# A change to a kernel

A Trainium2 kernel in Tile. Each change is traced through the code before it is run; then its result is given, and at the end why.

## The inputs

From the reference program:

~~~python
D_MODEL = 1024
BATCH = 1
SEQ = 1024
DEPTH = 2
CHUNK = 64
N_LEFT_CHUNKS = 8
BAND = (N_LEFT_CHUNKS + 1) * CHUNK
HEAD_DIM = 64
N_HEADS_A = 8
N_HEADS_B = 8
A_W = N_HEADS_A * HEAD_DIM
B_W = N_HEADS_B * HEAD_DIM
MIX_W = A_W + B_W
REL_CLIP = 256
Q_BLOCK = 128
LRU_WIDTH = D_MODEL
LRU_BLOCKS = 4
LRU_BLOCK_W = LRU_WIDTH // LRU_BLOCKS
CONV_WIDTH = 4
LRU_C = 8.0
D_FF = -(-(8 * D_MODEL) // (3 * 256)) * 256
RMS_EPS = 1e-6
N_ATTN_LAYERS = (DEPTH + 1) // 2
N_REC_LAYERS = DEPTH // 2
kernel_name = "hybrid_chunked_sb_rglru_trunk"
_drawn_inputs = setup_inputs
def setup_inputs(seed: int = 0) -> dict:
    key = jax.random.key(seed)
    ks = jax.random.split(key, 24)
    f32 = jnp.float32
    def nrm(k, shape, fan_in):
        return jax.random.normal(k, shape, f32) * (fan_in ** -0.5)
    def gain(k, shape):
        return 1.0 + 0.05 * jax.random.normal(k, shape, f32)
    u = jax.random.uniform(ks[12], (N_REC_LAYERS, LRU_WIDTH), f32, 0.9, 0.999)
    base = u ** (1.0 / LRU_C)
    lam = jnp.log(base) - jnp.log1p(-base)
    return {
        'x': jax.random.normal(ks[0], (BATCH, SEQ, D_MODEL), f32),
        'attn_w_in': nrm(ks[1], (N_ATTN_LAYERS, D_MODEL, 3 * MIX_W), D_MODEL),
        'attn_rel_bias': 0.2 * jax.random.normal(ks[2], (N_ATTN_LAYERS, N_HEADS_A, 2 * REL_CLIP + 1), f32),
        'attn_w_out': nrm(ks[3], (N_ATTN_LAYERS, MIX_W, D_MODEL), MIX_W),
        'rg_w_in': nrm(ks[4], (N_REC_LAYERS, D_MODEL, 2 * LRU_WIDTH), D_MODEL),
        'rg_conv_w': nrm(ks[5], (N_REC_LAYERS, CONV_WIDTH, 1, LRU_WIDTH), CONV_WIDTH),
        'rg_conv_b': 0.01 * jax.random.normal(ks[6], (N_REC_LAYERS, LRU_WIDTH), f32),
        'rg_w_a': nrm(ks[7], (N_REC_LAYERS, LRU_BLOCKS, LRU_BLOCK_W, LRU_BLOCK_W), LRU_BLOCK_W),
        'rg_b_a': 0.01 * jax.random.normal(ks[8], (N_REC_LAYERS, LRU_BLOCKS, LRU_BLOCK_W), f32),
        'rg_w_i': nrm(ks[9], (N_REC_LAYERS, LRU_BLOCKS, LRU_BLOCK_W, LRU_BLOCK_W), LRU_BLOCK_W),
        'rg_b_i': 0.01 * jax.random.normal(ks[10], (N_REC_LAYERS, LRU_BLOCKS, LRU_BLOCK_W), f32),
        'rg_lambda': lam,
        'rg_w_out': nrm(ks[11], (N_REC_LAYERS, LRU_WIDTH, D_MODEL), LRU_WIDTH),
        'norm_mix_pre': gain(ks[13], (DEPTH, D_MODEL)),
        'norm_mix_post': gain(ks[14], (DEPTH, D_MODEL)),
        'norm_ffn_pre': gain(ks[15], (DEPTH, D_MODEL)),
        'norm_ffn_post': gain(ks[16], (DEPTH, D_MODEL)),
        'ffn_w_gate': nrm(ks[17], (DEPTH, D_MODEL, D_FF), D_MODEL),
        'ffn_w_up': nrm(ks[18], (DEPTH, D_MODEL, D_FF), D_MODEL),
        'ffn_w_down': nrm(ks[19], (DEPTH, D_FF, D_MODEL), D_FF),
    }
def setup_inputs(seed=0):
    import zlib
    import numpy as np
    out = dict(_drawn_inputs(seed))
    spreads = {}
    factors = {'rg_b_a': 50.485, 'rg_b_i': 28.122}
    for name, (base, spread) in spreads.items():
        noise = np.random.default_rng([zlib.crc32(name.encode()), seed]).standard_normal(out[name].shape)
        drawn = base * np.exp(spread * noise) if base else spread * noise
        out[name] = __import__('jax').numpy.asarray(drawn.astype(out[name].dtype))
    for name, factor in factors.items():
        out[name] = (out[name] * factor).astype(out[name].dtype)
    return out
~~~

## The kernel

This version passes the check below. Parts that the changes do not touch are left out, as marked.

~~~python
from contextlib import ExitStack, contextmanager, nullcontext
import concourse.bass as bass
import concourse.tile as tile
from concourse import mybir
from concourse.masks import make_identity
from concourse._compat import with_exitstack
F32 = mybir.dt.float32
F32R = mybir.dt.float32r
BF16 = mybir.dt.bfloat16
AF = mybir.ActivationFunctionType
ALU = mybir.AluOpType
PSUM = bass.MemoryType.PSUM
P = 128
S = 1024
D = 1024
KT = D // P
HALF = 512
NT = S // P
FF = 2816
# ... lines 20 to 25 stand in the diff
    r, a = t
    o = [2 * a * P + k * P + 64 * r for k in range(2)]
    return [(slice(64 * k, 64 * k + 64), x[o[k]:o[k] + 64, :]) for k in range(2)]
class HiddenT:
    def __init__(self, trunk, pool):
        self.nc = trunk.nc
        self.half = [tuple(pool.tile([P, KT, HALF], F32R, tag="hT", bufs=4, name=trunk.uid("hT"))
                           for _ in range(2)) for _ in range(2)]
    def take(self, t, pst, scratch, pool):
        nc = self.nc
        if isinstance(t, tuple):
            r, a = t
            hh, hl = (h.rearrange("p k (a t r i) -> p k a t r i", a=2, t=2, r=2)[:, :, a % 2, :, r, :]
                      for h in self.half[a // 2])
            pst = [ps.rearrange("p a (t i) -> p a t i", t=2) for ps in pst]
        else:
            tok = slice((t % 4) * P, (t % 4) * P + P)
            hh, hl = (h[:, :, tok] for h in self.half[t // 4])
        for q, ps in enumerate(pst):
            hi = hh[:, 4 * q:4 * q + 4]
            self.last = nc.scalar.copy(hi, ps).ins
            nc.vector.tensor_tensor(hl[:, 4 * q:4 * q + 4], ps, hi.bitcast(F32), op=ALU.subtract)
class HiddenS:
    GROUPS = ((0, 2), (2, 1), (3, 4))
    def __init__(self, trunk, pool, tf=("tf", 1)):
        self.nc, self.uid, self.tf = trunk.nc, trunk.uid, tf
        self.g = [[pool.tile([P, n, 4, 512], F32R, tag=f"b{i}{z}", name=trunk.uid("hS"))
                   for z in range(2)] for i, (_, n) in enumerate(self.GROUPS)]
    def op(self, i, z, kt, cols):
        for (i0, n), g in zip(self.GROUPS, self.g):
            if i0 <= i < i0 + n:
                return g[z][:, i - i0, kt, cols]
    def take(self, t, pst, scratch, pool):
        nc = self.nc
        hf = scratch.rearrange("p (q a b) -> p q a b", q=2, a=4)
        for q, ps in enumerate(pst):
            nc.scalar.copy(hf[:, q], ps)
        lo, hi = slice(0, 64), slice(64, P)
        b11, b12, b21, b22 = hf[:, 0, :, lo], hf[:, 0, :, hi], hf[:, 1, :, lo], hf[:, 1, :, hi]
        tf = pool.tile([P, 4, 4, 64], F32, tag=self.tf[0], bufs=self.tf[1], name=self.uid("tf"))
        sub = lambda o, x, y: nc.vector.tensor_tensor(o, x, y, op=ALU.subtract)
        sub(tf[:, 0], b12, b11)
        sub(tf[:, 2], b22, b12)
        sub(tf[:, 1], b22, tf[:, 0])
        sub(tf[:, 3], b21, tf[:, 1])
        cols = slice(64 * t, 64 * t + 64)
# ... lines 72 to 77 stand in the diff
        nc = self.nc
        self.const = ctx.enter_context(tc.tile_pool(name="const", bufs=1))
        self.main = ctx.enter_context(tc.tile_pool(name="main", bufs=1))
        self.dram = ctx.enter_context(
            tc.tile_pool(name="dram", bufs=1, space=bass.MemoryType.DRAM))
        c = self.const
        self.ident = c.tile([P, P], F32, name="ident")
        make_identity(nc, self.ident)
        self.neghalf = c.tile([P, 1], F32, name="neghalf")
        nc.vector.memset(self.neghalf, -0.5)
        self.zero = c.tile([P, 1], F32, name="zero")
# ... lines 89 to 94 left out
    def pool(self, name, side="left"):
        with self.tc.tile_pool(name=name, bufs=1, side=side, reuse_waits="tile") as p:
            yield p
    def uid(self, s):
        self.n += 1
        return f"{s}{self.n}"
    def split(self, src, a, b, gain=None):
        nc, m = self.nc, self.main
        raw = m.tile([P, 1024], F32, tag="raw", bufs=3, name=self.uid("raw"))
        nc.sync.dma_start(raw.rearrange("p (a b) -> p a b", a=a), src)
        if gain is not None:
            v = raw.rearrange("p (a b) -> p a b", a=a)
            nc.vector.tensor_tensor(v, v, gain.rearrange("p (a o) -> p a o", o=1).to_broadcast([P, a, b]),
                                    op=ALU.mult)
        hi = m.tile([P, 1024], F32R, tag="w", bufs=8, name=self.uid("whi"))
        lo = m.tile([P, 1024], F32R, tag="w", bufs=8, name=self.uid("wlo"))
        nc.scalar.copy(hi, raw)
        nc.vector.tensor_tensor(lo, raw, hi.bitcast(F32), op=ALU.subtract)
        return (hi.rearrange("p (a b) -> p a b", a=a),
                lo.rearrange("p (a b) -> p a b", a=a))
# ... lines 115 to 118 left out
        for kt in range(KT):
# ... lines 120 to 122 left out
    def rstd(self, pool, parts, junk):
        nc = self.nc
        rs = pool.tile([P, 1], F32, tag="rs", bufs=4, name=self.uid("rs"))
        ss = [pool.tile([P, 1], F32, tag="ss", bufs=4, name=self.uid("ss")) for _ in parts]
        for p, o in zip(parts, ss):
            nc.scalar.activation(junk, p, AF.Square, accum_out=o)
        if len(parts) == 2:
            nc.gpsimd.tensor_tensor(ss[0], ss[0], ss[1], op=ALU.add)
        nc.gpsimd.tensor_scalar(rs, ss[0], 1.0 / D, EPS, op0=ALU.mult, op1=ALU.add)
        nc.gpsimd.tensor_tensor(rs, rs, self.neghalf, op=ALU.pow)
        return rs
    def gain(self, pool, tag, vec, bufs=1):
# ... lines 135 to 137 left out
    def load(self, dst, src):
        if self.mark is None:
            return self.nc.sync.dma_start(dst, src)
        with self.tc.issue_after(self.mark):
            return self.nc.sync.dma_start(dst, src)
    def pre_norm(self, pool, x, h, g, sink, t, psum):
        nc = self.nc
        rs = self.rstd(pool, [x], h)
        if g is None:
            nc.scalar.activation(h, x, AF.Copy, scale=rs)
        else:
            nc.vector.scalar_tensor_tensor(h, x, rs, g, op0=ALU.mult, op1=ALU.mult)
        pst = []
        for q in range(2):
            ps = psum()
            for j in range(4):
                kt = 4 * q + j
                nc.tensor.transpose(ps[:, j * P:(j + 1) * P], h[:, kt * P:(kt + 1) * P], self.ident)
            pst.append(ps.rearrange("p (a b) -> p a b", a=4))
        sink.take(t, pst, h, pool)
    def post_norm(self, ms, mg, x_src, x_dst, t, gpost, sink, pool):
        nc = self.nc
        x = pool.tile([P, D], F32, tag="nx", bufs=2, name=self.uid("x"))
        for d, s in rows(t, x_src):
            self.load(x[d, :], s)
        junk = pool.tile([P, D // len(ms)], BF16, tag="junk", bufs=1, name=self.uid("junk"))
        if mg is ms[0][1]:
            rs = self.rstd(pool, [m for _, m in ms], junk)
        for c, m in ms:
            nc.vector.tensor_tensor(mg[:, c], m, gpost[:, c], op=ALU.mult)
        if mg is not ms[0][1]:
            rs = self.rstd(pool, [m for _, m in ms], junk)
        nc.vector.scalar_tensor_tensor(x, mg, rs, x, op0=ALU.mult, op1=ALU.add)
        for k, (d, s) in enumerate(rows(t, x_dst)):
# ... lines 172 to 191 stand in the diff
        tt(a11, a22, a11, op=ALU.subtract)
        split("S2", a11)
        split("S3", a21)
        split("S1", a22)
        tt(a12, a12, a11, op=ALU.subtract)
        split("S4", a12)
        return q
    def product(self, ps, a, hS, i, cols, first, last):
        for kt in range(4):
            bh, bl = hS.op(i, 0, kt, cols), hS.op(i, 1, kt, cols)
# ... lines 202 to 262 stand in the diff
                        nc.sync.dma_start(qk[g][i], o[i])
                    return
                for p, vt in zip((2 * (g - 8), 2 * (g - 8) + 1), o):
                    if p >= 4:
                        nc.vector.tensor_copy(vl[:, p - 4, :], vt[:, P - 1::P])
                        d = st("vd")
                        nc.vector.tensor_tensor(d[:, 1:S], vt[:, 0:S - 1], vt[:, 1:S], op=ALU.subtract)
                        nc.scalar.activation(d[:, 0:1], vt[:, 0:1], AF.Copy, scale=-1.0)
                        vt = d
                    n = st("vn")
                    for b in range(2):
                        ps = self.psum_t()
                        for j in range(4):
                            t = 4 * b + j
                            nc.tensor.transpose(ps[:, j * P:(j + 1) * P], vt[:, t * P:(t + 1) * P], self.ident)
# ... lines 278 to 313 stand in the diff
                    return main.tile([P, S], F32, tag="raw", bufs=3, name=self.uid(name))
                return ap.tile([P, S], F32, tag="qkv", bufs=6, name=self.uid(name))
            q, k, v = tile("q"), tile("k"), tile("v")
            nc.sync.dma_start(q, qk[p][0])
            nc.sync.dma_start(k, qk[p][1])
            nc.sync.dma_start(v, vn[p])
            bias = [None, None]
            if p < 4:
                for h in range(2):
                    b = ap.tile([P, 640], F32, tag="bias", bufs=4, name=self.uid("bias"))
                    nc.sync.dma_start(b, bias_t[2 * p + h])
                    nc.gpsimd.tensor_scalar(b, b, -1.0, 1.0, op0=ALU.mult, op1=ALU.mult)
                    nc.gpsimd.memset(b[0:64, 576:640], BIG)
                    nc.gpsimd.memset(b[64:P, 0:64], BIG)
                    bias[h] = b
# ... lines 329 to 432 stand in the diff
        def act(kt, t0, n, pool, bufs, tag="act"):
            a = pool.tile([P, 384], F32, tag=tag, bufs=bufs, name=self.uid("act"))[:, :n * P]
            nc.sync.dma_start(a, aT[kt][:, t0 * P:(t0 + n) * P])
            return a
        def matmuls(ps, passes, first, last):
            for n in range(2):
                for i, (x, y) in enumerate(passes):
                    nc.tensor.matmul(ps[n], x, y[:, n, :], start=first and i == 0,
                                     stop=last and i == len(passes) - 1)
        def norm(t, ps):
            mg = ap.tile([P, D], F32, tag="mg", bufs=3, name=self.uid("mg"))
            ms = [(slice(i * 512, (i + 1) * 512), p) for i, p in enumerate(ps)]
            self.post_norm(ms, mg, x_src, x_dst, t, gpost, sink, ap)
        gpost = None
        for t0 in (0, 3):
            pst = [[self.psum() for _ in range(2)] for _ in range(3)]
            for kt in kts:
                pool, bufs = (self.apool, 1) if t0 == 0 and kt == kts[0] else (ap, 3)
                a = act(kt, t0, 3, pool, bufs)
                wh, wl = self.split(wv[kt], 2, 512)
                ah, al = (pool.tile([P, 384], F32R, tag=n, bufs=bufs, name=self.uid(n)) for n in ("ah", "al"))
                nc.scalar.copy(ah, a)
                nc.vector.tensor_tensor(al, a, ah.bitcast(F32), op=ALU.subtract)
                for t in range(3):
                    tok = slice(t * P, (t + 1) * P)
                    matmuls(pst[t], [(ah[:, tok], wh), (ah[:, tok], wl), (al[:, tok], wh)],
                            kt == kts[0], kt == kts[-1])
            if gpost is None:
# ... lines 461 to 463 left out
        rows, acts = [], []
        for i, kt in enumerate(kts):
            raw = self.main.tile([P, 2, 512], F32, tag="w", bufs=8, name=self.uid("raw"))
# ... lines 467 to 474 left out
    def gate_up(self, ap, hS, wg, wu, gain, gO):
        nc = self.nc
        def load(w, j, tags, after=None):
            a = []
            for k in range(2):
                raw = self.main.tile([P, 4, 256], F32, tag="raw", bufs=3, name=self.uid("raw"))
                src = w[k * 512:(k + 1) * 512, j * 256:(j + 1) * 256].rearrange("(k p) c -> p k c", p=P)
# ... lines 482 to 486 left out
            a11, a21 = a[0][:, :, 0:P], a[0][:, :, P:256]
            a12, a22 = a[1][:, :, 0:P], a[1][:, :, P:256]
# ... lines 489 to 492 left out
            def split(n, src):
                t = q[n]
                self.last = nc.scalar.copy(t[:, 0], src).ins
                nc.vector.tensor_tensor(t[:, 1], src, t[:, 0].bitcast(F32), op=ALU.subtract)
# ... lines 497 to 509 left out
        def product(ps, a, i, cols):
            for kt in range(4):
                bh, bl = hS.op(i, 0, kt, cols), hS.op(i, 1, kt, cols)
                nc.tensor.matmul(ps, a[:, 0, kt, :], bh, start=kt == 0, stop=False)
                nc.tensor.matmul(ps, a[:, 0, kt, :], bl, start=False, stop=False)
                nc.tensor.matmul(ps, a[:, 1, kt, :], bh, start=False, stop=kt == 3)
            return ps
        tt = nc.vector.tensor_tensor
        def blocks():
            return [ap.tile([P, 512], F32, tag="c", bufs=11, name=self.uid("c")) for _ in range(4)]
        def strassen(c, q, cols):
            s1, u2, u3, c22 = c
            def new():
                return self.psum()[:, :cols.stop - cols.start]
# ... lines 524 to 533 left out
        full, early, late = slice(0, 512), slice(0, 256), slice(256, 512)
# ... lines 535 to 564 left out
        nc, io = self.nc, self.io
# ... lines 566 to 570 left out
        def split(pool, tag, bufs, src):
            t = pool.tile([P, 2, 512], F32R, tag=tag, bufs=bufs, name=self.uid("o"))
            nc.scalar.copy(t[:, 0], src)
            tt(t[:, 1], src, t[:, 0].bitcast(F32), op=ALU.subtract)
            return t
# ... lines 576 to 579 left out
        def product(operands, first=0):
            ps = [self.psum() for _ in range(4)]
            js = [*range(first, NP), *range(first)]
            for j in js:
                a, b = operands(j)
                for t in range(4):
                    tok = slice(t * P, (t + 1) * P)
                    matmuls(ps[t], (a[:, 0, tok], a[:, 1, tok]), b, j == js[0], j == js[-1])
            return ps
        main = self.main
# ... lines 590 to 599 left out
                def fetch(name, j, src=None):
                    r = main.tile([P, 2, 512], F32, tag="raw", bufs=3, name=self.uid("raw"))
                    self.mark = nc.sync.dma_start(r[:, 0], gO[name][j]).ins
                    if src is not None:
                        nc.sync.dma_start(r[:, 1], src)
                    return r[:, 0], r[:, 1]
# ... lines 606 to 652 left out
                    r = main.tile([P, 2, 512], F32, tag="raw", bufs=3, name=self.uid("raw"))
# ... lines 654 to 661 left out
                        r = main.tile([P, 2, 512], F32, tag="raw", bufs=3, name=self.uid("raw"))
# ... lines 663 to 680 left out
    def recurrent(self, ap, hT, yT):
        nc, io = self.nc, self.io
        w_in = io["rg_w_in"]
        ys = []
        cols = ap.tile([P, KT, 8], F32, name="cols")
# ... lines 686 to 692 left out
        nc.scalar.activation(e1, e1, AF.Exp, scale=-1.0)
        nc.scalar.activation(l1, e1, AF.Ln, bias=1.0)
# ... lines 695 to 699 left out
        psum = self.psum
# ... lines 701 to 705 left out
        self.last = None
        def tmp(z):
            return ap.tile([P, S], F32, tag="ri", bufs=5, name=self.uid("ri"))
        xcs = {}
        def xr(cs):
# ... lines 711 to 714 left out
            for half in range(2):
                for c in cs:
# ... lines 717 to 726 left out
                    nc.scalar.activation(xc[:, hs], ps, AF.Identity,
                                         scale=cols[:, c, 3:4], bias=cols[:, c, 4:5])
# ... lines 729 to 739 left out
        def gates(b):
            raw = self.split(io["rg_w_ai"][b].rearrange("z (k p) j -> p (z k) j", p=P), 4, 256)
            wh, wl = raw
            ri = {}
            for jt in range(2):
                c = 2 * b + jt
                js = slice(jt * P, (jt + 1) * P)
                for z in range(2):
                    o = tmp(z)
                    for half in range(2):
                        hs = slice(half * HALF, (half + 1) * HALF)
# ... lines 751 to 766 left out
            for jt in range(2):
# ... lines 768 to 774 left out
                nc.vector.tensor_tensor_scan(a2, a, i, 0.0, op0=ALU.mult, op1=ALU.add)
                ys.append(a2)
        def gp(c):
            w = w_load(c * P)
            for half in range(2):
                hs = slice(half * HALF, (half + 1) * HALF)
                ps = psum()
                self.proj_T(ps, w, slice(0, P), hT, half)
                t = ap.tile([P, 512], F32, tag="gt", bufs=1, name=self.uid("gt"))
                act(t, ps, AF.Gelu_apprx_tanh)
                nc.vector.tensor_tensor(ys[c][:, hs], ys[c][:, hs], t, op=ALU.mult)
# ... lines 786 to 792 left out
        xr([7])
        gp(0); gp(1)
        gates(3)
        for c in range(2, 8):
            gp(c)
    def run(self, out, stop=None):
        io, tc, nc, ctx = self.io, self.tc, self.nc, self.ctx
        x = io["x"]
        oT = [self.dram.tile([P, S], F32, name=f"oT{p}") for p in range(8)]
        yT = [self.dram.tile([P, S], F32, name=f"yT{c}") for c in range(KT)]
        xs = [self.dram.tile([S, D], F32, name=f"xs{i}") for i in range(3)] + [out]
# ... lines 804 to 818 stand in the diff
            gO["A12"] = self.dram.tile([P, NF // 2, 512], F32, name=f"gA12_{l}")
# ... lines 820 to 826 stand in the diff
            with pool("o0", "right") as ap:
                self.out_product(ap, oT,
                                 io["attn_w_out"], x, xs[0], io["norm_mix_post"][0],
                                 hS, [4, 5, 6, 7, 0, 1, 2, 3])
            if stop == 0:
                return
            gO = ffn(0, hS)
        with ExitStack() as c:
            sinks = []
            @contextmanager
            def sink():
                sinks.append(HiddenT(self, c.enter_context(pool("h1", "right"))))
# ... lines 839 to 844 left out
        with pool("s1") as sp:
            hS = HiddenS(self, sp)
            with pool("o2", "right") as ap:
                self.out_product(ap, yT,
                                 io["rg_w_out"], xs[1], xs[2], io["norm_mix_post"][1],
                                 hS, list(range(KT)))
            if stop == 2:
                return
            gO = ffn(1, hS)
        self.down(1, gO, xs[2], xs[3], nullcontext)
# ... lines 855 to 864 left out
    at = lambda c: np.arange(c, c + P)
    cols = [np.concatenate([at(128 * p), at(512 + 128 * p)]) for p in range(4)]
# ... lines 867 to 878 left out
def kernel(**inputs):
# ... lines 880 to 884 left out
    arrays, io = {}, {}
    for name, a in layout(inputs).items():
        arrays[f"in_{name}_dram"] = a
        io[name] = nc.dram_tensor(f"in_{name}_dram", a.shape, _mybir.dt.from_np(a.dtype), kind="ExternalInput").ap()
# ... lines 889 to 893 left out
~~~

## The check

Each version is built for the chip and then run in the instruction-level simulator with its race detector on. The run must end, and the outputs must be finite and agree with the reference within bounds. A version can fail by a data race, a semaphore race, a deadlock, NaN or inf, wrong values, a read of memory that it has not written, or a refusal by the build. The simulator fills memory that was never written with NaN and refuses most reads of bytes that still belong to an earlier tile. Tile gives a tile its slot at its first write; tiles of one tag take their slots in the order in which the code first writes them, while other ready work may be reordered; a deadlock over slots is found when the kernel is built.

## Change 1, to the kernel above

~~~diff
--- before.py
+++ after.py
@@ -20,6 +20,7 @@
 NF = FF // P
 EPS = 1e-6
 BIG = 1e30
+FULL = slice(0, 512)
 def rows(t, x):
     if not isinstance(t, tuple):
         return [(slice(0, P), x[t * P:(t + 1) * P, :])]
@@ -72,6 +73,45 @@
         for src, (h, l) in zip((hf[:, :, :, lo], hf[:, 1:2, :, hi], tf), self.g):
             self.last = nc.scalar.copy(h[:, :, :, cols], src).ins
             sub(l[:, :, :, cols], src, h[:, :, :, cols].bitcast(F32))
+class HiddenH:
+    op = HiddenS.op
+    GROUPS = HiddenS.GROUPS
+    def __init__(self, trunk, pool):
+        self.nc = trunk.nc
+        self.g = [[pool.tile([P, n, 4, 512], F32R, tag=f"b{i}{z}", name=trunk.uid("hS"))
+                   for z in range(2)] for i, (_, n) in enumerate(self.GROUPS)]
+        self.f = {}
+    def take(self, t, ps, new):
+        nc = self.nc
+        cols = slice((t % 4) * P, (t % 4) * P + P)
+        cast = nc.scalar.copy
+        view = lambda x: x.rearrange("p (q a b) -> p q a b", q=2, a=4)
+        def sub(o, x, y, eng=nc.vector):
+            eng.tensor_tensor(o, x, y, op=ALU.subtract)
+        if t < 4:
+            f = self.f[t] = view(new())
+            h, l = self.g[0]
+            for q in range(2):
+                hi = h[:, q, :, cols]
+                cast(hi, ps[q])
+                nc.vector.tensor_copy(f[:, q], ps[q])
+                sub(l[:, q, :, cols], ps[q], hi.bitcast(F32))
+            return
+        b12, b22 = ps
+        f, e = self.f[t - 4], view(new())
+        h, l = self.g[2]
+        cast(e[:, 1], b12)
+        sub(f[:, 0], b12, f[:, 0])
+        sub(e[:, 1], b22, e[:, 1])
+        sub(e[:, 0], b22, f[:, 0])
+        sub(f[:, 1], f[:, 1], e[:, 0], nc.gpsimd)
+        hi = self.g[1][0][:, 0, :, cols]
+        cast(hi, b22)
+        sub(self.g[1][1][:, 0, :, cols], b22, hi.bitcast(F32))
+        for src, i, eng in ((e, slice(1, 3), nc.vector), (f, slice(0, 4, 3), nc.gpsimd)):
+            hi = h[:, i, :, cols]
+            cast(hi, src)
+            sub(l[:, i, :, cols], src, hi.bitcast(F32), eng)
 class Trunk:
     def __init__(self, ctx, tc, io):
         self.ctx, self.tc, self.nc, self.io = ctx, tc, tc.nc, io
@@ -172,20 +212,23 @@
             (nc.scalar if k and sink is None else nc.sync).dma_start(s, x[d, :])
         if sink is not None:
             self.pre_norm(pool, x, mg, None, sink, t, self.psum_t)
-    def left_operands(self, raw, tags):
+    NAMES = ("A11", "A12", "S2", "S3", "S1", "S4", "A22")
+    def left_operands(self, raw, tags, q=None):
         nc = self.nc
         a11, a21 = raw[0][:, :, 0:P], raw[0][:, :, P:256]
         a12, a22 = raw[1][:, :, 0:P], raw[1][:, :, P:256]
-        q = {}
-        for name, (pool, tag, bufs) in zip(("A11", "A12", "S2", "S3", "S1", "S4", "A22"), tags):
+        there = q is not None
+        q = q or {}
+        for name, (pool, tag, bufs) in zip(self.NAMES[len(q):], tags):
             q[name] = pool.tile([P, 2, 4, P], F32R, tag=tag, bufs=bufs, name=self.uid("q"))
         def split(n, src):
             t = q[n]
             self.last = nc.scalar.copy(t[:, 0], src).ins
             nc.vector.tensor_tensor(t[:, 1], src, t[:, 0].bitcast(F32), op=ALU.subtract)
         tt = nc.vector.tensor_tensor
-        split("A11", a11)
-        split("A12", a12)
+        if not there:
+            split("A11", a11)
+            split("A12", a12)
         split("A22", a22)
         tt(a22, a21, a22, op=ALU.add)
         tt(a21, a11, a21, op=ALU.subtract)
@@ -202,61 +245,69 @@
             for n, (x, y) in enumerate(((a[:, 0, kt, :], bh), (a[:, 0, kt, :], bl), (a[:, 1, kt, :], bh))):
                 self.nc.tensor.matmul(ps, x, y, start=first and kt == 0 and n == 0,
                                       stop=kt == 3 and n == 2, skip_group_check=True)
-    def chain(self, pool, q, hS, cols, out, scale):
-        nc = self.nc
-        n = cols.stop - cols.start
-        stt = nc.vector.scalar_tensor_tensor
+    def head(self, pool, q, hS, out, scale):
+        nc = self.nc
+        x, z = self.psum(), self.psum()
+        self.product(x, q["A11"], hS, 0, FULL, True, False)
+        s1 = pool.tile([P, 512], F32, tag="s", bufs=3, name=self.uid("s"))
+        nc.scalar.activation(s1, x, AF.Copy, scale=scale)
+        self.product(z, q["A12"], hS, 1, FULL, True, True)
+        nc.vector.scalar_tensor_tensor(out[0], z, scale, s1, op0=ALU.mult, op1=ALU.add)
+        return x
+    def body(self, pool, q, hS, out, scale, x):
+        nc = self.nc
         def tmp():
-            return pool.tile([P, 512], F32, tag="s", bufs=3, name=self.uid("s"))[:, :n]
-        x, y, z = (self.psum()[:, :n] for _ in range(3))
-        view = lambda v: v.rearrange("p (t i) -> p t i", i=64)
-        self.product(x, q["A11"], hS, 0, cols, True, False)
-        s1 = tmp()
-        nc.scalar.activation(s1, x, AF.Copy, scale=scale)
-        self.flush()
-        self.product(z, q["A12"], hS, 1, cols, True, True)
-        stt(out[0], view(z), scale, view(s1), op0=ALU.mult, op1=ALU.add)
-        self.product(x, q["S2"], hS, 4, cols, False, False)
+            return pool.tile([P, 512], F32, tag="s", bufs=3, name=self.uid("s"))
+        self.product(x, q["S2"], hS, 4, FULL, False, False)
         u2 = tmp()
         nc.scalar.copy(u2, x)
-        self.product(y, q["S3"], hS, 5, cols, True, False)
-        self.product(x, q["S1"], hS, 3, cols, False, False)
+        y = self.psum()
+        self.product(y, q["S3"], hS, 5, FULL, True, False)
+        self.product(x, q["S1"], hS, 3, FULL, False, False)
         v = tmp()
         nc.scalar.copy(v, x)
-        nc.vector.tensor_tensor(out[3], view(y), view(v), op=ALU.add)
+        nc.vector.tensor_tensor(out[3], y, v, op=ALU.add)
         def rest():
-            self.product(x, q["S4"], hS, 2, cols, False, True)
-            nc.scalar.activation(out[1], view(x), AF.Copy, scale=scale)
-            self.product(y, q["A22"], hS, 6, cols, False, True)
-            nc.vector.tensor_tensor(out[2], view(y), view(u2), op=ALU.add)
+            self.product(x, q["S4"], hS, 2, FULL, False, True)
+            nc.scalar.activation(out[1], x, AF.Copy, scale=scale)
+            self.product(y, q["A22"], hS, 6, FULL, False, True)
+            nc.vector.tensor_tensor(out[2], y, u2, op=ALU.add)
         self.pending = rest
     def flush(self):
         if self.pending is not None:
             self.pending()
         self.pending = None
     def attention_in(self, x_src, w_in, qk, vn, vl, hp):
-        nc, tc = self.nc, self.tc
+        nc = self.nc
         with self.pool("atin") as ap:
             main = self.main
-            hS = HiddenS(self, hp, ("w2", 6))
-            tags = [(main, "w", 8), (ap, "w2", 6)]
-            mixed = [tags[i] for i in (0, 1, 0, 1, 0, 0, 1)]
-            def weights(g, tags=mixed):
-                raw = []
+            hS = HiddenH(self, hp)
+            w, w2 = (main, "w", 8), (ap, "w2", 6)
+            def raw(shape):
+                return main.tile(shape, F32, tag="raw", bufs=3, name=self.uid("raw"))
+            def first_two(g):
+                r = raw([P, 2, 4, P])
+                q = {}
+                for k, n in enumerate(self.NAMES[:2]):
+                    nc.sync.dma_start(r[:, k], w_in[g, k][:, :, 0:P])
+                    t = q[n] = main.tile([P, 2, 4, P], F32R, tag="w", bufs=8, name=self.uid("q"))
+                    nc.scalar.copy(t[:, 0], r[:, k])
+                    nc.vector.tensor_tensor(t[:, 1], r[:, k], t[:, 0].bitcast(F32), op=ALU.subtract)
+                return q
+            def weights(g, tags, q=None):
+                rs = []
                 for k in range(2):
-                    r = main.tile([P, 4, 256], F32, tag="raw", bufs=3, name=self.uid("raw"))
+                    r = raw([P, 4, 256])
                     nc.sync.dma_start(r, w_in[g, k])
-                    raw.append(r)
-                return self.left_operands(raw, tags)
+                    rs.append(r)
+                return self.left_operands(rs, tags, q)
             def st(name):
                 return ap.tile([P, S], F32, tag="st", bufs=5, name=self.uid(name))
-            def halves(t, cols):
-                v = t.rearrange("p (t r i) -> p t r i", t=NT, r=2)
-                t0, t1 = cols.start // 64, cols.stop // 64
-                return v[:, t0:t1, 0], v[:, t0:t1, 1]
-            def group(g, q, cols, o):
-                out = [*halves(o[0], cols), *halves(o[1], cols)]
-                self.chain(ap, q, hS, cols, out, -0.125 if g < 8 else 1.0)
+            def blocks():
+                o = [st("o"), st("o")]
+                return o, [o[i][:, c * 512:c * 512 + 512] for i in range(2) for c in range(2)]
+            def scale(g):
+                return -0.125 if g < 8 else 1.0
             def done(g, o):
                 if g < 8:
                     for i in range(2):
@@ -278,36 +329,60 @@
                         (nc.scalar.copy if b else nc.vector.tensor_copy)(n[:, b * 512:b * 512 + 512], ps)
                     nc.sync.dma_start(vn[p], n)
             order = [4, 10, 5, 6, 11, 7, 8, 0, 1, 9, 2, 3]
+            early = order[:2]
+            g = None
+            def new():
+                return ap.tile([P, D], F32, tag="w2", bufs=6, name=self.uid("f"))
             xt = []
             for t in range(NT):
                 x = st("x0")
                 nc.sync.dma_start(x, x_src[t * P:(t + 1) * P, :])
-                xt.append(x)
                 if t == 0:
                     g = self.gain(ap, "w2", self.io["norm_mix_pre"][0], 6)
-                    q0 = weights(order[0], tags[:1] * 7)
+                xt.append(x)
+            heads = {}
             for t, x in enumerate(xt):
-                h = ap.tile([P, D], F32, tag="w2", bufs=6, name=self.uid("h0"))
-                self.pre_norm(ap, x, h, g, hS, t, self.psum_t)
-            o = [[st("o"), st("o")] for _ in range(2)]
+                junk = ap.tile([P, D], BF16, tag="s", bufs=3, name=self.uid("junk"))
+                rs = self.rstd(ap, [x], junk)
+                nc.gpsimd.tensor_tensor(x, x, g, op=ALU.mult)
+                dg = ap.tile([P, P], F32, tag="dg", bufs=1, name=self.uid("dg"))
+                nc.vector.tensor_scalar(dg, self.ident, rs, None, op0=ALU.mult)
+                ps = []
+                for k in range(2):
+                    b = self.psum_t()
+                    for j in range(4):
+                        kt = 4 * k + j
+                        nc.tensor.matmul(b[:, j * P:(j + 1) * P], x[:, kt * P:(kt + 1) * P], dg,
+                                         start=True, stop=True)
+                    ps.append(b.rearrange("p (a b) -> p a b", a=4))
+                hS.take(t, ps, new)
+                if t in (0, 2):
+                    n = early[t // 2]
+                    heads[n] = first_two(n)
             self.pending = None
-            full, early, late = slice(0, 512), slice(0, 256), slice(256, 512)
-            group(order[0], q0, early, o[0])
-            q1 = weights(order[1])
-            group(order[1], q1, early, o[1])
-            group(order[0], q0, late, o[0])
-            group(order[1], q1, late, o[1])
-            done(order[0], o[0])
-            last = (order[1], o[1])
-            for g in order[2:]:
-                o = [st("o"), st("o")]
-                group(g, weights(g), full, o)
-                done(*last)
-                last = (g, o)
+            held = {}
+            for n in early:
+                o, out = blocks()
+                held[n] = heads[n], o, out, self.head(ap, heads[n], hS, out, scale(n))
+            last = None
+            for m, n in enumerate(order):
+                if n in held:
+                    q, o, out, x = held[n]
+                    weights(n, [w, w, w, w2, w] if m == 0 else [w2, w, w2, w2, w], q)
+                    self.flush()
+                else:
+                    o, out = blocks()
+                    q = weights(n, [w, w2, w, w2, w, w, w2])
+                    x = self.head(ap, q, hS, out, scale(n))
+                    self.flush()
+                if last is not None:
+                    done(*last)
+                self.body(ap, q, hS, out, scale(n), x)
+                last = (n, o)
             self.flush()
             done(*last)
-    def attention_core(self, qk, vn, vl, bias_t, o_dst, ap):
-        nc, main = self.nc, self.main
+    def attention_core(self, qk, vn, vl, bias_t, o_dst, ap, pp):
+        nc, main, tc = self.nc, self.main, self.tc
         def fetch(p, first):
             def tile(name):
                 if first:
@@ -329,104 +404,131 @@
             return q, k, v.rearrange("p (t c) -> p t c", t=NT), bias
         def span(p, i):
             return (max(0, i - 4) if p < 4 else 0), i + 1
-        def scores(p, io, i):
+        rows = [slice(0, 64), slice(64, P)]
+        self.run_of = None
+        def run(jobs):
+            after = self.run_of
+            with tc.issue_after(after) if after else nullcontext():
+                for job in jobs:
+                    self.run_of = job().ins
+        def scores(p, io, i, spare):
             q, k, v, bias = io
             k0, k1 = span(p, i)
             n = (k1 - k0) * P
-            n_c = 1 if n <= 512 else 2
-            w = n // n_c
-            rows = [slice(0, 64), slice(64, P)]
-            pr = [main.tile([P, 1024], F32, tag="w", bufs=8, name=self.uid("pr")) for _ in range(2)]
-            if p < 4:
-                mn = [[ap.tile([P, 1], F32, tag="mn", bufs=16, name=self.uid("mn")) for _ in range(n_c)]
-                      for _ in range(2)]
-                sm = [ap.tile([P, 1], F32, tag="sm", bufs=8, name=self.uid("sm")) for _ in range(2)]
-            for c in range(n_c):
-                ks = slice(k0 * P + c * w, k0 * P + c * w + w)
-                cs = slice(c * w, c * w + w)
-                sc = [self.psum()[:, :w] for _ in range(2)]
-                for h in range(2):
-                    nc.tensor.matmul(sc[h], q[rows[h], i * P:(i + 1) * P], k[rows[h], ks], start=True, stop=True)
-                for h in range(2):
-                    if p < 4:
-                        off = 640 - n + c * w
-                        nc.vector.tensor_tensor_reduce(
-                            pr[h][:, cs], sc[h], bias[h][:, off:off + w], 1.0, 3e38,
-                            op0=ALU.add, op1=ALU.min, accum_out=mn[h][c])
-                    else:
-                        nc.scalar.activation(pr[h][:, cs], sc[h], AF.Sigmoid)
+            pr = [ap.tile([P, 1024], F32, tag="pr", bufs=12, name=self.uid("pr")) if spare else
+                  main.tile([P, 1024], F32, tag="w", bufs=8, name=self.uid("pr")) for _ in range(2)]
+            sc = [pp.tile([P, 1024], F32, tag="sc", bufs=2, name=self.uid("sc")) for _ in range(2)]
+            def score(h, c):
+                e = min(c + 512, n)
+                return lambda: nc.tensor.matmul(sc[h][:, c:e], q[rows[h], i * P:(i + 1) * P],
+                                                k[rows[h], k0 * P + c:k0 * P + e], start=True, stop=True)
+            run([score(h, c) for c in range(0, n, 512) for h in range(2)])
             for h in range(2):
-                r = pr[h][:, :n]
+                r, c = pr[h][:, :n], sc[h][:, :n]
                 if p < 4:
-                    if n_c == 2:
-                        nc.vector.tensor_tensor(mn[h][0], mn[h][0], mn[h][1], op=ALU.min)
-                    nc.scalar.activation(r, r, AF.Exp, bias=mn[h][0], scale=-1.0, accum_out=sm[h])
-                    nc.vector.reciprocal(sm[h], sm[h])
-                    nc.gpsimd.tensor_scalar(r, r, sm[h], 1.0, op0=ALU.mult, op1=ALU.mult)
+                    mn, sm = (ap.tile([P, 1], F32, tag=t, bufs=12, name=self.uid(t)) for t in ("mn", "sm"))
+                    nc.vector.tensor_tensor_reduce(r, c, bias[h][:, 640 - n:640], 1.0, 3e38,
+                                                   op0=ALU.add, op1=ALU.min, accum_out=mn)
+                    nc.scalar.activation(r, r, AF.Exp, bias=mn, scale=-1.0, accum_out=sm)
+                    nc.vector.reciprocal(sm, sm)
+                    nc.gpsimd.tensor_scalar(r, r, sm, 1.0, op0=ALU.mult, op1=ALU.mult)
                 else:
+                    nc.scalar.activation(r, c, AF.Sigmoid)
                     nc.gpsimd.affine_select(r[:, n - P:n], r[:, n - P:n], pattern=[[-1, P]],
                                             compare_op=ALU.is_gt, fill=1.0, base=0, channel_multiplier=1)
                     nc.vector.tensor_tensor_scan(r[:, ::-1], r[:, ::-1], self.zero.to_broadcast([P, n]),
                                                  1.0, op0=ALU.mult, op1=ALU.add)
             return pr
-        turn = [0]
-        def mix(p, io, i0, pr, ob):
-            v = io[2]
+        def batches(p, i0):
             (a0, a1), (b0, b1) = span(p, i0), span(p, i0 + 1)
-            both = range(b0, a1)
+            banks = [[(i, kb, h) for h in range(2) for i in range(2)] for kb in range(b0, a1)]
             edges = [(0, kb) for kb in range(a0, b0)] + [(1, kb) for kb in range(a1, b1)]
-            batches = [[(i, kb, h) for h in range(2) for i in range(2)] for kb in both]
-            batches.append([(i, kb, h) for i, kb in edges for h in range(2)])
-            ops = self.psum()[:, :256]
-            for n, batch in enumerate(batches):
-                tr = self.psum_t()
-                pt = ap.tile([P, 512], F32, tag="pt", bufs=4, name=self.uid("pt"))
-                for j, (i, kb, h) in enumerate(batch):
-                    o = (kb - (a0, b0)[i]) * P
-                    nc.tensor.transpose(tr[:, j * P:(j + 1) * P], pr[i][h][:, o:o + P], self.ident)
-                w = len(batch) * P
-                turn[0] += 1
-                if p < 4 and turn[0] % 2:
-                    nc.vector.tensor_copy(pt[:, :w], tr[:, :w])
+            banks.append([(i, kb, h) for i, kb in edges for h in range(2)])
+            n = -(-len(banks) // 3)
+            cut = [len(banks) * k // n for k in range(n + 1)]
+            return [banks[a:b] for a, b in zip(cut, cut[1:])], len(banks) - 1
+        def turn(p, pr, i0, batch):
+            starts = span(p, i0)[0], span(p, i0 + 1)[0]
+            tr = pp.tile([P, 1536], F32, tag="tr", bufs=1, name=self.uid("tr"))
+            pt = ap.tile([P, 1536], F32, tag="pt", bufs=3, name=self.uid("pt"))
+            def job(b, j, i, kb, h):
+                o = (kb - starts[i]) * P
+                return lambda: nc.tensor.transpose(tr[:, b * 512 + j * P:b * 512 + j * P + P],
+                                                   pr[i][h][:, o:o + P], self.ident)
+            run([job(b, j, *blk) for b, bank in enumerate(batch) for j, blk in enumerate(bank)])
+            ends = [b * 512 + len(bank) * P for b, bank in enumerate(batch)]
+            if p >= 4 or len(batch) < 2:
+                cut = [(0, ends[min(1, len(ends) - 1)], nc.scalar.copy)]
+                if len(ends) == 3:
+                    cut.append((1024, ends[2], nc.scalar.copy))
+            else:
+                cut = [(0, 512, nc.vector.tensor_copy), (512, ends[-1], nc.scalar.copy)]
+            for a, b, copy in cut:
+                copy(pt[:, a:b], tr[:, a:b])
+            return pt
+        def values(p, v, ops, batch, pt, first, last):
+            jobs = []
+            for b, bank in enumerate(batch):
+                o = b * 512
+                if not (last and b == len(batch) - 1):
+                    jobs += [(bank[0][1], h, slice(0, 256), pt[:, o + h * 256:o + h * 256 + 256])
+                             for h in range(2)]
                 else:
-                    nc.scalar.copy(pt[:, :w], tr[:, :w])
-                if n < len(both):
-                    jobs = [(batch[0][1], h, slice(0, 256), pt[:, h * 256:h * 256 + 256]) for h in range(2)]
-                else:
-                    jobs = [(kb, h, slice(i * P, i * P + P), pt[:, j * P:j * P + P])
-                            for j, (i, kb, h) in enumerate(batch)]
-                for kb, h, cols, rhs in jobs:
-                    hs = slice(h * 64, h * 64 + 64)
-                    nc.tensor.matmul(ops[hs, cols], v[:, kb, hs], rhs, start=n == 0,
-                                     stop=n == len(batches) - 1, skip_group_check=True)
+                    jobs += [(kb, h, slice(i * P, i * P + P), pt[:, o + j * P:o + j * P + P])
+                             for j, (i, kb, h) in enumerate(bank)]
+            def job(n, kb, h, cols, rhs):
+                hs = rows[h]
+                return lambda: nc.tensor.matmul(ops[hs, cols], v[:, kb, hs], rhs, start=first and n < 2,
+                                                stop=last and n >= len(jobs) - 4, skip_group_check=True)
+            run([job(n, *j) for n, j in enumerate(jobs)])
+        steps = [(p, i0) for p in (4, 5, 6, 7, 0, 1, 2, 3) for i0 in range(0, NT, 2)]
+        ios = {4: fetch(4, True)}
+        pr = {}
+        def ahead(s, i):
+            if s >= len(steps):
+                return
+            p, i0 = steps[s]
+            if i0 == 0 and i == 0 and p != 4:
+                ios[p] = fetch(p, False)
+            pr.setdefault(s, []).append(scores(p, ios[p], i0 + i, s % 3 == 2 or s >= len(steps) - 3))
+        for s in range(2):
             for i in range(2):
-                o = ob[:, (i0 + i) * P % 512:(i0 + i) * P % 512 + P]
-                if p < 4:
-                    if i == 0:
-                        nc.scalar.copy(ob[:, i0 * P % 512:i0 * P % 512 + 256], ops)
-                else:
+                ahead(s, i)
+        waiting = None
+        ob = o_bank = None
+        def finish(p, i0, ops, ob):
+            if p < 4:
+                nc.scalar.copy(ob[:, i0 * P % 512:i0 * P % 512 + 256], ops)
+            else:
+                for i in range(2):
+                    o = ob[:, (i0 + i) * P % 512:(i0 + i) * P % 512 + P]
                     nc.scalar.activation(o, ops[:, i * P:i * P + P], AF.Identity,
                                          bias=vl[:, p - 4, i0 + i:i0 + i + 1])
             if i0 % 4 == 2:
                 nc.sync.dma_start(o_dst[p][:, (i0 // 4) * 512:(i0 // 4) * 512 + 512], ob)
-        seq = [4, 5, 6, 7, 0, 1, 2, 3]
-        ios = {4: fetch(4, True)}
-        held = None
-        for m, p in enumerate(seq):
-            for i0 in range(0, NT, 2):
-                pr = [scores(p, ios[p], i0 + i) for i in range(2)]
-                if held is not None:
-                    mix(*held)
-                if i0 == 0 and m < 7:
-                    ios[seq[m + 1]] = fetch(seq[m + 1], False)
-                if i0 % 4 == 0:
-                    ob = ap.tile([P, 512], F32, tag="ob", bufs=2, name=self.uid("ob"))
-                held = (p, ios[p], i0, pr, ob)
-        mix(*held)
+        for s, (p, i0) in enumerate(steps):
+            if i0 % 4 == 0:
+                ob = ap.tile([P, 512], F32, tag="ob", bufs=2, name=self.uid("ob"))
+                o_bank = pp.tile([P, 512], F32, tag="o", bufs=1, name=self.uid("pso"))
+            ops = o_bank[:, i0 * P % 512:i0 * P % 512 + 256]
+            bs, _ = batches(p, i0)
+            for b, batch in enumerate(bs):
+                pt = turn(p, pr[s], i0, batch)
+                if waiting is not None:
+                    waiting()
+                if b == 0:
+                    ahead(s + 2, 0)
+                if b == len(bs) - 1:
+                    ahead(s + 2, 1)
+                def waiting(b=b, batch=batch, pt=pt, p=p, i0=i0, ops=ops, ob=ob, n=len(bs)):
+                    values(p, ios[p][2], ops, batch, pt, b == 0, b == n - 1)
+                    if b == n - 1:
+                        finish(p, i0, ops, ob)
+        waiting()
     def psum(self):
-        return self.pp.tile([P, 512], F32, tag="mm", bufs=6, name=self.uid("ps"))
+        return self.pp.tile([P, 512], F32, tag="mm", bufs=self.banks[0], name=self.uid("ps"))
     def psum_t(self):
-        return self.pp.tile([P, 512], F32, tag="tr", bufs=2, name=self.uid("pst"))
+        return self.pp.tile([P, 512], F32, tag="tr", bufs=self.banks[1], name=self.uid("pst"))
     def out_product(self, ap, aT, w, x_src, x_dst, gpost_v, sink, kts):
         nc = self.nc
         wv = [w[kt * P:(kt + 1) * P, :].rearrange("p (a b) -> p a b", a=2) for kt in range(KT)]
@@ -804,15 +906,18 @@
         if stop is not None:
             xs[stop] = out
         pool = self.pool
-        self.pp = ctx.enter_context(tc.tile_pool(name="pp", bufs=1, space=PSUM, reuse_waits="tile"))
         ctx.enter_context(tc.tile_pool(name="edge", bufs=1, side="right")).tile([P, 16], F32, name="edge")
         qk = [[self.dram.tile([P, S], F32, name=f"qk{p}_{i}") for i in range(2)] for p in range(8)]
         vn = [self.dram.tile([P, S], F32, name=f"vn{p}") for p in range(8)]
         vl = self.const.tile([P, 4, NT], F32, name="vl")
-        with pool("h0", "right") as hp:
+        with pool("h0", "right") as hp, tc.tile_pool(name="pin", bufs=1, space=PSUM, reuse_waits="tile") as self.pp:
+            self.banks = 5, 3
             self.attention_in(x, io["attn_w_in"], qk, vn, vl, hp)
-        with pool("core", "right") as cp:
-            self.attention_core(qk, vn, vl, io["bias_t"], oT, cp)
+        self.apool = ctx.enter_context(tc.tile_pool(name="first", bufs=1, side="right", reuse_waits="tile"))
+        with pool("core", "right") as cp, tc.tile_pool(name="pcore", bufs=1, space=PSUM, reuse_waits="tile") as pc:
+            self.attention_core(qk, vn, vl, io["bias_t"], oT, cp, pc)
+        self.banks = 6, 2
+        self.pp = ctx.enter_context(tc.tile_pool(name="pp", bufs=1, space=PSUM, reuse_waits="tile"))
         def ffn(l, hS):
             gO = {n: [self.dram.tile([P, 512], F32, name=f"g{n}_{l}_{j}") for j in range(NF // 2)]
                   for n in ("A11", "S2", "S3", "S1", "A22", "S4")}
@@ -820,7 +925,6 @@
             with pool(f"f{l}") as ap:
                 self.gate_up(ap, hS, io["ffn_w_gate"][l], io["ffn_w_up"][l], self.gcol[:, l], gO)
             return gO
-        self.apool = ctx.enter_context(tc.tile_pool(name="first", bufs=1, side="right", reuse_waits="tile"))
         nc.sync.dma_start(self.gcol, io["gcol"])
         with pool("s0") as sp:
             hS = HiddenS(self, sp)
~~~

### Trace

1. Hunks in order.
- `FULL` is a new constant.
- `HiddenH` holds F32R groups of 2, 1 and 4 blocks, with features split by half and tokens split at 512.
- `left_operands` can accept A11 and A12 ready made.
- `chain` becomes `head` and `body`; PSUM tag `mm` holds x, y, z, and tag `s` (3) holds s1, u2, v.
- `attention_in` normalises by a matmul with `dg` (new tag, 1 buffer); tags `w`, `w2`, `st`, `raw` are reused.
- `attention_core` gets PSUM tags `sc` (2), `tr` (1), `o` (1), SBUF tags `pr` (12) and `pt` (3), and ordered PE runs.
- `psum` and `psum_t` read `self.banks`; `run` opens pools `pin`, `pcore`, then `pp`, and opens `first` earlier.

2. PSUM space. `pin` has 5 + 3 = 8 banks. `pcore`: `sc` is 4 KiB, so 2 x 2 banks; `tr` is 6 KiB, 3 banks; `o` is 1. That is 8. `pp` has 6 + 2. The first two pools close before the next opens, and `attention_core` calls neither `self.psum` nor `self.psum_t`. It fits.

3. SBUF during `attention_in` is near the limit, so in bytes per partition: hS 2 x 7 x 8192 = 114688; `w` 32768 and `raw` 12288; `st` 20480; `s` 6144; `w2` 24576; `dg` 512. The sum is 211456 against about 212,800 (about 208 KiB), leaving about 1,300. Printed small tiles: ident 512, `vl` 128, edge 64, two columns 64, `rs` and `ss` 256, in all 1024. About 300 remain for the left-out constants, `gcol` among them. Those lines are unseen. The change adds only `dg`, as the old `tf` shared `w2`. Likely to fit, not proved.

4. Does `HiddenH.take` form the old blocks? Old: T0 = b12-b11, T1 = b22-T0, T2 = b22-b12, T3 = b21-T1. For t=4, f holds b11, b21 of t=0. `sub(f[:, 0], b12, f[:, 0])` is T0; e[1] = b12, then b22-b12 = T2; e[0] = b22-f[0] = T1; f[1] = b21-e[0] = T3. e goes to `slice(1, 3)`, f to `slice(0, 4, 3)`, meaning 0 and 3. Group 1 gets b22. At t=7 cols are 384:512, so all are written.

5. Operand legality there: each Vector subtract has one PSUM input, as the Trainium skill requires. The `nc.gpsimd` subtracts take f, e[0] and a group tile, all SBUF. Whether GpSimd may write F32R the Trainium skill does not say; nothing printed refuses it.

6. Normalisation: `x.T @ dg` with dg = diag(rs) gives features by tokens scaled by rs, and x was multiplied by g after the Square read it. The four `start=True` matmuls in one bank use disjoint columns and none accumulates later, so cleared bits lose no data.

7. Tag `w2`: g, f0..f3 and e4 make 6. At t=5 e5 needs a slot; e4 and f0 end with t=4. Later: S4 of group 4 plus S2, S1, S4 of group 10 is 4; for group 5, one pending plus three. No shortage.

8. Tag `w`: `first_two` writes 4 tiles. `weights` for m=0 writes A22, S2, S3, S1 there, reaching 8 exactly, even with no head finished. At m=1 A22 and S3 come; both heads have released their four. At m=2 four come (A11, S2, S1, S4) with A22 of group 10 pending. Names match: `NAMES[len(q):]` begins at S2.

9. Tag `st`: eight x tiles in five slots; x5 waits for x0's matmuls. Could the `raw` load of `first_two(4)`, coded after x7, hold a Scalar copy ahead of t=1's Square? Only if every queue kept code order; different tags and ready work may be reordered, and `raw` is free. Later, at m=2: o10 (two), o5[0], d, n make five; the second d takes the first v tile's slot, whose readers are done. `o5[1]` is first written in `body`, after `done`.

10. `mm`: x4, x10 held and y4 make three; at m=2 x10, y10, x5, z5 make four of five. x is started in `head`, then added to in `body` with no other start in its bank. `s`: u2 pending, s1, v fit three. Output order matches C11, C12, C21, C22, and o columns are now plain token order, as `vt` and the DMAs use.

11. `attention_core`, `pr` slots. Steps 0 and 1 take 8 of `w`. At s=0 step 2 uses `pr`; at s=1 step 3 needs `w`: step 0 is finished, step 1 holds 4, so 8. At s=2 step 4 needs 4 beside step 3's 4. Last: steps 29, 30, 31 hold 12 of `pr`. The two `sc` tiles of a run are freed by DVE or ACT work that needs only those slots, so the ordered runs make no cycle.

12. Batches by hand. p=4, i0=0: two banks, one batch. i0=6: 7 + 1 banks, n=3, cuts 0, 2, 5, 8, never above 3. p=0, i0=4: 4 + 1 banks, cuts 0, 2, 5. Copies: p=4 with three banks copies 0:1024 and 1024:ends[2]; p=0 copies 0:512 and 512:ends[-1]. Only the very last bank is partial, so no unwritten PSUM column is read. `values` uses the same last-bank test, and blocks are ordered h*2+i as `h * 256` expects.

13. The `o` bank is shared by two steps. Step i0=2 starts with `start=True` in columns 256:512, clearing bits of the whole bank on its quadrants. Would step 0's sums still be open? Its final `waiting` run precedes the next step's values in the same tile and bank, where Tile keeps TensorE instructions in queue order, and only bits are cleared. The ACT read in `finish` against PE writes is serialised by Tile.

14. Scores: each matmul stays in one bank (512 then the rest); h=0 and h=1, being different row tiles, write separate `sc` tiles. The 640- and 1024-wide reads cross banks; the Trainium skill says one instruction may read several banks.

15. `qkv` (6): p+1 is fetched at p's third step, after p-1's v was last read at p's first step. `bias` holds 4 likewise. `vl`, `qk`, `vn` are written by `done` before any fetch.

16. Forecast: no certain fault found. Remaining risks are the SBUF margin of step 3 (refusal by the build) and the F32R write by GpSimd. The riskiest new access is the second start in the `o` bank. A pass is expected.

Verdict before the run: it passes the check (chance of passing: 80 in 100).

### Result

The version passed the check. It also gave the right result on a Trainium2 chip.

## Why change 1 passed

A near version deadlocked:

~~~text
DeadlockException: Deadlock detected!
Tile sc838_4289 (needed by I-4291, InstMatmult from kernel.py::423) is waiting for a slot of tag 'sc' of pool 'pcore' (bufs=2); all of that tag's slots are held by sc830_4269, sc831_4270.
Tile pr828_4267 (needed by I-4277, InstCustomDveAnt from kernel.py::430) is waiting for a slot of tag 'pr' of pool 'core' (bufs=4); all of that tag's slots are held by pr806_4189, pr807_4190, pr816_4227, pr817_4228.
Tile raw929_4708 (needed by I-4709, InstDMACopy from kernel.py::144) is waiting for a slot of tag 'raw' of pool 'main' (bufs=3); all of that tag's slots are held by raw911_4618, raw917_4648, raw923_4678.
[cut]
~~~

From that version to this one:

~~~diff
--- before.py
+++ after.py
@@ -416,5 +416,5 @@
             k0, k1 = span(p, i)
             n = (k1 - k0) * P
-            pr = [ap.tile([P, 1024], F32, tag="pr", bufs=4, name=self.uid("pr")) if spare else
+            pr = [ap.tile([P, 1024], F32, tag="pr", bufs=12, name=self.uid("pr")) if spare else
                   main.tile([P, 1024], F32, tag="w", bufs=8, name=self.uid("pr")) for _ in range(2)]
             sc = [pp.tile([P, 1024], F32, tag="sc", bufs=2, name=self.uid("sc")) for _ in range(2)]
@@ -914,4 +914,5 @@
             self.banks = 5, 3
             self.attention_in(x, io["attn_w_in"], qk, vn, vl, hp)
+        self.apool = ctx.enter_context(tc.tile_pool(name="first", bufs=1, side="right", reuse_waits="tile"))
         with pool("core", "right") as cp, tc.tile_pool(name="pcore", bufs=1, space=PSUM, reuse_waits="tile") as pc:
             self.attention_core(qk, vn, vl, io["bias_t"], oT, cp, pc)
@@ -925,5 +926,4 @@
                 self.gate_up(ap, hS, io["ffn_w_gate"][l], io["ffn_w_up"][l], self.gcol[:, l], gO)
             return gO
-        self.apool = ctx.enter_context(tc.tile_pool(name="first", bufs=1, side="right", reuse_waits="tile"))
         nc.sync.dma_start(self.gcol, io["gcol"])
         with pool("s0") as sp:
~~~

The riskiest place is the tail of `attention_core`. `scores` takes `pr` slots when `s % 3 == 2 or s >= len(steps) - 3`. There are 32 steps, so steps 29, 30 and 31 all use `pr`, four tiles each. Scores are issued two steps ahead, and `run` chains every PE job with `tc.issue_after(after)`. With `bufs=12` the three steps fit exactly.

With `bufs=4` one step fills the tag. The message shows this: `pr828_4267`, needed by a Vector instruction, waits while `pr806_4189`, `pr807_4190`, `pr816_4227` and `pr817_4228` hold all four slots. By the counter in the names, `pr828` belongs to the call of `scores` right after theirs, and only at the tail do two steps in a row use `pr`, so these are step 29's tiles and `pr828` is step 30's. Then `sc830_4269` and `sc831_4270` are not read out, and the matmul needing `sc838_4289` waits for a slot. Step 29's transposes, which would free its `pr` tiles, stand behind that matmul in the chain, so the cycle closes.

The wait of `raw929_4708` is likely downstream. The bufs edit alone was not run. The rule, that a slot is freed only after its readers and the chain fixes their order, comes from the code and the message.

The trace in hindsight. Step 11 decided it: "steps 29, 30, 31 hold 12 of `pr`" is the count that the near version broke. False there: the DVE or ACT work "needs only those slots". For p < 4 the reduce also writes `mn` and the Exp writes `sm`, tags of 12 each, freed without PE work. Step 5's "each Vector subtract has one PSUM input" is false: the last one, on `e`, reads SBUF twice; at most one holds. The result settles step 3's space margin, which rested on left-out constants, and the GpSimd write of F32R in step 5, on the chip as well. Step 9 left the engine order of the `raw` copy as a guess; no deadlock followed.

To carry over. When scores are issued steps ahead under a fixed PE order, count the tiles of each slot tag live at the loop's tail, where the choice of tag changes, and compare that with `bufs`.
